# A change to a kernel

A Trainium2 kernel in raw Bass. Each change is traced through the code before it is run; then its result is given, and at the end why.

## The inputs

From the reference program:

~~~python
D_MODEL = 1024
BATCH = 1
SEQ = 256
DEPTH = 1
N_META = 16
N_HEADS = 16
N_KV_HEADS = 4
HEAD_DIM = 64
Q_PER_KV = N_HEADS // N_KV_HEADS
Q_DIM = N_HEADS * HEAD_DIM
KV_DIM = N_KV_HEADS * HEAD_DIM
WINDOW = 128
ATT_BLOCK = 128
N_BUCKETS = 32
MAX_DISTANCE = 128
SSM_EXPAND = 2
D_INNER = SSM_EXPAND * D_MODEL
SSM_HEAD_DIM = 64
N_SSM_HEADS = D_INNER // SSM_HEAD_DIM
N_GROUPS = 4
HEADS_PER_GROUP = N_SSM_HEADS // N_GROUPS
D_STATE = 128
CONV_WIDTH = 4
CONV_DIM = D_INNER + 2 * N_GROUPS * D_STATE
CHUNK = 128
DT_MIN = 0.001
DT_MAX = 0.1
N_EXPERTS = 32
TOP_K = 4
D_FF = D_MODEL
SWIGLU_ALPHA = 1.702
SWIGLU_LIMIT = 7.0
MOE_BLOCK = 256
N_BRANCHES = 2
EPS = 1e-5
IN_SIZES = (Q_DIM, KV_DIM, KV_DIM, D_INNER, CONV_DIM, N_SSM_HEADS, N_BRANCHES * D_MODEL)
IN_DIM = sum(IN_SIZES)
kernel_name = "hybrid_swa_ssd_moe_block"
_drawn_inputs = setup_inputs
def setup_inputs(seed: int = 0) -> dict:
    key = jax.random.key(seed)
    ks = jax.random.split(key, 24)
    def nrm(k, shape, scale):
        return jax.random.normal(k, shape, jnp.float32) * scale
    def gain(k, shape):
        return 1.0 + nrm(k, shape, 0.02)
    dt0 = jnp.exp(jax.random.uniform(ks[8], (DEPTH, N_SSM_HEADS), jnp.float32)
                  * (math.log(DT_MAX) - math.log(DT_MIN)) + math.log(DT_MIN))
    return {
        "x": nrm(ks[0], (BATCH, SEQ, D_MODEL), 1.0),
        "meta_tokens": nrm(ks[1], (N_META, D_MODEL), 1.0),
        "rel_bias": nrm(ks[2], (N_BUCKETS, N_HEADS), 0.5),
        "norm_mix_g": gain(ks[3], (DEPTH, D_MODEL)),
        "w_in": nrm(ks[4], (DEPTH, D_MODEL, IN_DIM), D_MODEL ** -0.5),
        "attn_sinks": nrm(ks[5], (DEPTH, N_HEADS), 0.5),
        "conv_w": nrm(ks[6], (DEPTH, CONV_WIDTH, CONV_DIM), CONV_WIDTH ** -0.5),
        "conv_b": nrm(ks[7], (DEPTH, CONV_DIM), 0.01),
        "dt_bias": dt0 + jnp.log(-jnp.expm1(-dt0)),
        "a_log": jnp.log(jax.random.uniform(ks[9], (DEPTH, N_SSM_HEADS), jnp.float32, 1.0, 16.0)),
        "d_skip": gain(ks[10], (DEPTH, N_SSM_HEADS)),
        "ssm_norm_g": gain(ks[11], (DEPTH, D_INNER)),
        "w_attn_br": nrm(ks[12], (DEPTH, Q_DIM, D_MODEL), Q_DIM ** -0.5),
        "w_ssm_br": nrm(ks[13], (DEPTH, D_INNER, D_MODEL), D_INNER ** -0.5),
        "w_out": nrm(ks[14], (DEPTH, D_MODEL, D_MODEL), D_MODEL ** -0.5),
        "norm_ffn_g": gain(ks[15], (DEPTH, D_MODEL)),
        "w_router": nrm(ks[16], (DEPTH, D_MODEL, N_EXPERTS), D_MODEL ** -0.5),
        "b_router": nrm(ks[17], (DEPTH, N_EXPERTS), 0.01),
        "w_exp_in": nrm(ks[18], (DEPTH, N_EXPERTS, D_MODEL, 2 * D_FF), D_MODEL ** -0.5),
        "b_exp_in": nrm(ks[19], (DEPTH, N_EXPERTS, 2 * D_FF), 0.01),
        "w_exp_out": nrm(ks[20], (DEPTH, N_EXPERTS, D_FF, D_MODEL), D_FF ** -0.5),
        "b_exp_out": nrm(ks[21], (DEPTH, N_EXPERTS, D_MODEL), 0.01),
        "norm_final_g": gain(ks[22], (D_MODEL,)),
    }
def setup_inputs(seed=0):
    import zlib
    import numpy as np
    out = dict(_drawn_inputs(seed))
    spreads = {}
    factors = {'attn_sinks': 8.0, 'b_exp_in': 8.0, 'b_exp_out': 8.0, 'norm_final_g': 2.83}
    for name, (base, spread) in spreads.items():
        noise = np.random.default_rng([zlib.crc32(name.encode()), seed]).standard_normal(out[name].shape)
        drawn = base * np.exp(spread * noise) if base else spread * noise
        out[name] = jnp.asarray(drawn.astype(out[name].dtype))
    for name, factor in factors.items():
        out[name] = (out[name] * factor).astype(out[name].dtype)
    return out
~~~

## The kernel

This version passes the check below. Parts that the changes do not touch are left out, as marked.

~~~python
import math
from contextlib import ExitStack
import numpy as np
import concourse.bass as bass
from concourse import mybir
F32 = mybir.dt.float32
BF16 = mybir.dt.bfloat16
U32 = mybir.dt.uint32
I32 = mybir.dt.int32
ALU = mybir.AluOpType
ACT = mybir.ActivationFunctionType
AX = mybir.AxisListType.X
P = 128
D = 1024
KT = D // P
# ... lines 16 to 29 left out
CAP = 64
PASSES = SEQ // CAP
# ... lines 32 to 63 left out
    def link(self, ins):
        self.n += 1
        ins.then_inc(self.sem, 1)
        self.eng.wait_ge(self.sem, self.base + self.n)
def hybrid_layer(nc, x, meta, rel, g_mix, w_in, sinks, conv_w, conv_b, dt_bias, a_log, d_skip, g_ssm,
                 w_att, w_ssm, w_out, g_ffn, w_rt, b_rt, w1, b1, w2, b2, g_fin, c_sq, c_oh, out):
    ctx = ExitStack()
    with ctx:
# ... lines 72 to 74 left out
            return ctx.enter_context(nc.semaphore(name))
        ring = sb("ring", [P, SLOTS, SLOT])
        squares = sb("squares", [P, 5, P])
        ident, tri_le, tri_gt, ones, iota2 = (squares[:, i, :] for i in range(5))
        wdt = sb("wdt", [P, KT, SH])
        wrt = sb("wrt", [P, KT, E])
        rows = sb("rows", [P, 2, P])
        cols = sb("cols", [P, 152])
        col_cw, col_cb = cols[:, 0:96], cols[:, 96:120]
        col_gmix, col_gffn, col_gssm = cols[:, 120:128], cols[:, 128:136], cols[:, 136:152]
        dtb, alog, dskip, brt = (sb(n, [P, 32]) for n in ("dtb", "alog", "dskip", "brt"))
        sink_nat, sink_p = sb("sink_nat", [P, HEADS]), sb("sink_p", [P, HEADS])
        half_neg = sb("half_neg", [P, 8])
        ssq, rstd = sb("ssq", [P, 8]), sb("rstd", [P, 8])
        dts = sb("dts", [P, 7, 96])
        dt, aa, ncum = dts[:, 0, :], dts[:, 1, :], dts[:, 5, :]
        decays = sb("decays", [P, 3, 3, SH])
        stats = sb("stats", [P, 6, 4])
        tab = sb("tab", [NB + 1, 2, HEADS])
        arena = sb("arena", [P, 25408])
        def at(off, *shape, dt=F32):
            n = int(np.prod(shape))
            words = n if dt != BF16 else n // 2
            v = arena[:, off:off + words]
            if dt != F32:
                v = v.bitcast(dt)
            if len(shape) == 1:
                return v
            names = "abcd"[:len(shape)]
            return v.rearrange(f"p ({' '.join(names)}) -> p {' '.join(names)}",
                               **{names[i]: shape[i] for i in range(len(shape))})
        uT = at(0, KT, NT)
        yaT = at(2176, KT, SEQ)
        bT, cT = at(4224, G, NT), at(5312, G, NT)
        xTC = at(6400, 2, DI)
        bTC = at(10496, 2, G * NS)
        R = 11520
        qT = at(R, KT, SEQ)
        kT = at(R + 2048, KV // 2, NT)
        vTC = at(R + 3136, 3, KV * HD)
        toep = at(R + 3904, HEADS, LK)
        xin = at(R + 3904, 3, D)
        dtT = at(6400, NT)
        cumT = at(6400, 2, BLK)
        logit = at(R + 10560, 2, 2, LK)
        ohs = at(R + 10560, 2, VL)
        avec = at(R + 11360, 2, VL)
        pT = at(R + 12224, 2, 640)
        zy = at(R, 2, DI)
        hst = at(R + 4096, G, HPG * HD)
        S0 = R + 6144
        spare = ring[:, FSLOTS:SLOTS - 2, :].rearrange("p s w -> p (s w)")
        def spare_at(off, a, b):
            return spare[:, off:off + a * b].rearrange("p (a b) -> p a b", a=a)
        xpre, cv, sg = spare_at(0, 2, 276), spare_at(552, 2, NT), spare_at(1096, 2, NT)
        xs = spare_at(1640, 3, NT)
        xm, xdec0 = spare[:, 2456:2968], spare[:, 2968:3480]
        ztmp = spare_at(2 * SLOT, 2, 512)
        cumbc = at(S0, 2, HPG, BLK)
        em = at(S0 + 2048, 2, HPG, BLK)
        smask = at(S0 + 4096, BLK)
        xdt = at(S0 + 4352, 2, HPG, HD)
        xdec = at(S0 + 5376, HPG, HD)
        ysum = at(S0 + 5888, HPG, HD)
        sq_scratch = at(R + 12544, 512)
        yT = at(S0, 16, SEQ)
        mT = at(0, KT, SEQ)
        gsig = ring[:, SLOTS - 2:SLOTS, :].rearrange("p s (a b) -> p (s a) b", b=512)
        gmul = at(R + 12288, 2, 512)
        gffn4 = at(2176, 256)
# ... lines 145 to 156 stand in the diff
        lg, mk, left, off, expl = (router_words[:, 64 * i:64 * i + 64].rearrange("p (c e) -> p c e", c=2) for i in range(5))
        gsel0 = router_words[:, 320:448].rearrange("p (c n) -> p c n", c=2)
        usel = at(R + 4096, KT, CAP)
        hT = at(R + 4608, 2, 2, P)
# ... lines 161 to 167 stand in the diff
        ident3 = at(SM + 256, 40)
        ofl = at(SM + 296, 8)
        maskb = at(SM + 304, 2, E, dt=BF16)
        tri_lt_b, ones_b = at(SM + 336, P, dt=BF16), at(SM + 400, P, dt=BF16)
        topv, negm, wsum = at(SM + 464, 2, 8), at(SM + 480, 2, 1), at(SM + 484, 2, 1)
        def ring_pair(j):
            return ring[:, 2 * j:2 * j + 2, :].rearrange("p s w -> p (s w)")
        even_bufs = [at(6400, BUF), ring_pair(4), at(R, BUF), at(R + 6144, BUF), ring_pair(1), ring_pair(5)]
        odd_bufs = [ring_pair(3), ring_pair(2), ring_pair(0), at(0, BUF)]
        DOUBLED = range(len(odd_bufs))
        gfin, fin = odd_bufs[0][:, 0:D], odd_bufs[0][:, D:3 * D].rearrange("p (c d) -> p c d", c=2)
        bank = [ctx.enter_context(nc.psum_tensor(f"bank{i}", [P, 512], F32)) for i in range(8)]
        bias_rows = nc.dram_tensor("bias_rows", (HEADS, 2, VL), F32, kind="Internal").ap()
        cum_rows = nc.dram_tensor("cum_rows", (G, 2, HPG, BLK), F32, kind="Internal").ap()
        slot_loaded = [sem(f"slot_loaded{i}") for i in range(SLOTS)]
        slot_used = sem("slot_used")
        even_loaded = [sem(f"even_loaded{i}") for i in range(PARTS)]
        odd_loaded = [sem(f"odd_loaded{i}") for i in DOUBLED]
        const_in, vec_in, row_in, rel_in = (sem(n) for n in ("const_in", "vec_in", "row_in", "rel_in"))
        x_in, ident_in = [sem(f"x_in{c}") for c in range(3)], sem("ident_in")
        xT_ready, uT_even, uT_odd, warm_set, pads_set, last_ssq, last_rstd, meta_ready = (sem(n) for n in (
            "xT_ready", "uT_even", "uT_odd", "warm_set", "pads_set", "last_ssq", "last_rstd", "meta_ready"))
        toep_out, toep_in, xres_in, b1_in, b1_spread, b2_in, gfin_in, out_done = (sem(n) for n in (
            "toep_out", "toep_in", "xres_in", "b1_in", "b1_spread", "b2_in", "gfin_in", "out_done"))
        dve_chain, act_chain = sem("dve_chain"), sem("act_chain")
        zeros_set, sq_done, ssq_ready, rstd_ready, un_ready, acc_final, tail_chain = (sem(n) for n in (
            "zeros_set", "sq_done", "ssq_ready", "rstd_ready", "un_ready", "acc_final", "tail_chain"))
        tile_ready, tile_saved = sem("tile_ready"), sem("tile_saved")
        rows_T, cols_saved, tab_ready, avec_ready, avec_saved = (sem(n) for n in (
            "rows_T", "cols_saved", "tab_ready", "avec_ready", "avec_saved"))
        cumT_saved, cum_out, cumbc_ready, cumbc_in = sem("cumT_saved"), sem("cum_out"), sem("cumbc_ready"), [sem(f"cumbc_in{i}") for i in range(2)]
        a_ready, cum_ready, decay_ready, alog_exp, nabs_ready, dt_exp = (sem(n) for n in (
            "a_ready", "cum_ready", "decay_ready", "alog_exp", "nabs_ready", "dt_exp"))
        qk_ready, logit_done, max_ready, exp_ready, p_ready, pt_ready, ptm_saved, ptb_saved, pv_ready, ya_saved = (
            sem(n) for n in ("qk_ready", "logit_done", "max_ready", "exp_ready", "p_ready", "pt_ready",
                             "ptm_saved", "ptb_saved", "pv_ready", "ya_saved"))
        conv_ready, csig_ready, xs_ready, tr_ready, tr_saved, xdec0_ready, st0_ready, st0_saved, z_ready, z_saved = (
            sem(n) for n in ("conv_ready", "csig_ready", "xs_ready", "tr_ready", "tr_saved", "xdec0_ready",
                             "st0_ready", "st0_saved", "z_ready", "z_saved"))
        cb_ready, e_ready, m_ready, y_ready, y_done, yn_ready = (sem(n) for n in (
            "cb_ready", "e_ready", "m_ready", "y_ready", "y_done", "yn_ready"))
        y_read = sem("y_read")
        gate_ready, gate_saved, branch_used, gsig_ready, m_done, h_ready, h_done = (sem(n) for n in (
            "gate_ready", "gate_saved", "branch_used", "gsig_ready", "m_done", "h_ready", "h_done"))
        u2_ready, u2_saved, u2_last_saved, lg_ready, b2_cleared, topexp_in, topexp_ready, mask_ready, rank_ready, u_ready = (
            sem(n) for n in ("u2_ready", "u2_saved", "u2_last_saved", "lg_ready", "b2_cleared", "topexp_in", "topexp_ready",
                             "mask_ready", "rank_ready", "u_ready"))
        wo_half, gat_half, usel_half = sem("wo_half"), sem("gat_half"), sem("usel_half")
        b1_ready, flag_ready, hid_ready = sem("b1_ready"), sem("flag_ready"), sem("hid_ready")
        g_ready, gat_ready, s2_ready, s2_saved, usel_ready, glu_ready, esig_ready, hs_ready, hT_ready, hT_saved = (
            sem(n) for n in ("g_ready", "gat_ready", "s2_ready", "s2_saved", "usel_ready", "glu_ready",
                             "esig_ready", "hs_ready", "hT_ready", "hT_saved"))
        b_ready, gw_ready, ye_saved, last_sc_ready, fin_ready = (sem(n) for n in (
            "b_ready", "gw_ready", "ye_saved", "last_sc_ready", "fin_ready"))
        def cols_of(w, c0, kt=KT, k0=0, n=256):
            return w[k0 * P:(k0 + kt) * P, c0:c0 + n].rearrange("(k p) c -> p k c", p=P)
        def slot_view(s, *shape):
            names = "abc"[:len(shape)]
            return ring[:, s, 0:int(np.prod(shape))].rearrange(
                f"p ({' '.join(names)}) -> p {' '.join(names)}", **{names[i]: shape[i] for i in range(len(shape))})
        chunks = []
        def add(*parts):
            chunks.append(parts)
            return len(chunks) - 1
        K8 = (lambda s: slot_view(s, KT, 256))
        K4 = (lambda s: slot_view(s, 4, 512))
        ckv = [add((K4, cols_of(w_in, COL_K, kt=4, k0=4 * h, n=512))) for h in range(2)]
        cq = [[add((K4, cols_of(w_in, COL_Q + 512 * j, kt=4, k0=4 * h, n=512))) for h in range(2)] for j in range(2)]
        cg = [[add((K8, cols_of(w_in, COL_G + D * gi + 256 * dp))) for gi in range(2)] for dp in range(4)]
        conv_tiles = [16 + i for i in range(8)] + list(range(16))
# ... lines 238 to 257 left out
        loaded_at, seen, before, held = [], [0] * SLOTS, [], [None] * SLOTS
# ... lines 259 to 295 left out
        def cum_of(it):
            return bass.AP(cum_rows.tensor, it * HPG * BLK, [[0, P], [1, HPG * BLK]])
# ... lines 298 to 314 left out
        def expert_sources(e, ahead=0):
            one = bass.ds(e, 1)
# ... lines 317 to 322 left out
        def _(sp):
# ... lines 324 to 400 left out
            sp.dma_start(gfin, bass.AP(g_fin.tensor, 0, [[0, P], [1, D]])).then_inc(gfin_in, 16)
# ... lines 402 to 406 left out
        def _(pool):
# ... lines 408 to 421 left out
            for dst, src, n in ((dtb, dt_bias, SH), (alog, a_log, SH), (dskip, d_skip, SH), (brt, b_rt, E),
                                (sink_nat, sinks, HEADS)):
                pool.dma_start(dst[:, :], bass.AP(src.tensor, 0, [[0, P], [1, n]])).then_inc(vec_in, 16)
# ... lines 425 to 430 left out
            def toeplitz(x0, half, n):
                return bass.AP(bias_rows.tensor, half * VL + x0, [[1, P], [2 * VL, HEADS], [1, n]])
# ... lines 433 to 448 left out
            for n in range(1, 7):
# ... lines 450 to 458 left out
                if n == 4:
# ... lines 460 to 462 left out
                    for half in range(2):
                        pool.dma_start(ysb[CAP * half:CAP * half + E, :], b2[:, 512 * half:512 * half + 512]).then_inc(b2_in, 16)
        @block.scalar
        def _(act):
# ... lines 467 to 474 left out
            for c, r in ((0, META), (1, P), (2, P)):
                act.wait_ge(x_in[c], 16)
                squared(sc.activation(uT.rearrange("p k n -> p (k n)")[0:r, 0:D], xin[0:r, c, :], ACT.Square,
# ... lines 478 to 637 left out
            def h_square(c, n):
                act.wait_ge(h_done, n + 1 if c == 0 else 3 + 2 * n)
                squared(sc.activation(squared_out, acc[:, c, 512 * n:512 * n + 512], ACT.Square,
# ... lines 641 to 647 left out
            def u_norm(c):
                act.wait_ge(u2_ready, 2 if c == 0 else 5)
                act.wait_ge(rstd_ready, 4 + c)
                sc.activation(acc[:, c, :], acc[:, c, :], ACT.Copy, scale=rstd[:, 4 + c:5 + c]).then_inc(u_ready, 1)
# ... lines 652 to 670 left out
            def expert(t):
                for half in range(2):
                    act.wait_ge(glu_ready, t * 2 + half + 1)
                    sc.activation(sig[:, half, :], glu[:, half, :], ACT.Sigmoid, scale=ALPHA).then_inc(esig_ready, 1)
# ... lines 675 to 691 left out
            for i in range(4):
                act.wait_ge(last_sc_ready, i + 1)
                squared(sc.activation(glu.rearrange("p a b -> p (a b)"), bank[i][:, :], ACT.Square,
                                      accum_out=ssq[:, i:i + 1]), 15 + i + 1)
        @block.vector
        def _(dve):
# ... lines 698 to 710 left out
            done(v.tensor_scalar(ssq[:, 0:2], ssq[:, 0:2], 1.0 / D, EPS, ALU.mult, ALU.add), ssq_ready, 1)
            dve.wait_ge(sq_done, 3)
            done(v.tensor_scalar(ssq[:, 2:3], ssq[:, 2:3], 1.0 / D, EPS, ALU.mult, ALU.add), last_ssq, 1)
# ... lines 714 to 753 left out
            def att_max(t):
# ... lines 755 to 768 left out
                ch.link(v.tensor_tensor(stats[:, 2, :].rearrange("p (h n) -> p h n", n=2), sk, mx, ALU.subtract))
# ... lines 770 to 896 left out
                    group_scale(0)
                if it == 5:
                    group_norm(0)
            group_scale(1)
            group_norm(1)
            ch.link(v.tensor_tensor(tri_lt_b, tri_le, ident, ALU.subtract))
            ch.link(v.tensor_copy(ones_b, ones))
            ch.link(v.memset(pos, -1.0))
            ch.link(v.memset(wtok, 0.0))
            ch.link(v.memset(ident3, 0.0))
            for i in range(3):
                ch.link(v.tensor_copy(ident3[E * i:E * i + E, 0:E], ident[E * i:E * i + E, E * i:E * i + E]))
            dve.wait_ge(gsig_ready, 8)
            for d in range(8):
                if d == 6:
                    dve.wait_ge(b1_in, 16)
                    ch.link(v.tensor_copy(b1all[0:E, :], b1raw[0:E, :]))
                    ch.link(v.tensor_tensor(b1raw[0:E, :], b1raw[0:E, :], b1all[0:E, :], ALU.subtract))
                    ch.link(v.tensor_copy(b1mid[0:E, :], b1raw[0:E, :]))
                    ch.link(v.tensor_tensor(b1raw[0:E, :], b1raw[0:E, :], b1mid[0:E, :], ALU.subtract))
                    done(v.tensor_copy(b1lo[0:E, :], b1raw[0:E, :]), b1_ready, 1)
                dve.wait_ge(branch_used, branch_done(d // 2))
                ch.link(v.tensor_tensor(gmul[:, d % 2, :], gsig[:, d, :], bank[d % 4][:, :], ALU.mult))
                done(v.tensor_tensor(mT[:, d, :], gmul[:, d % 2, 0:256], gmul[:, d % 2, 256:512], ALU.add), m_done, d + 1)
            def h_save(c, s0, s1, count):
                n = s0 // 2
                done(v.tensor_copy(acc[:, c, :].rearrange("p (s k q) -> p s q k", s=4, k=2)[:, s0:s1, :, :],
                                   bank[2 * c + n][:, 256 * (s0 % 2):256 * (s0 % 2) + 256 * (s1 - s0)].rearrange(
                                       "p (s q k) -> p s q k", s=s1 - s0, k=2)), h_done, count)
            def h_scale(c):
                dve.wait_ge(sq_done, 11 + 2 * c + 2)
                ch.link(v.tensor_tensor(ssq[:, 4 + c:5 + c], ssq[:, 2 * c:2 * c + 1], ssq[:, 2 * c + 1:2 * c + 2], ALU.add))
                done(v.tensor_scalar(ssq[:, 4 + c:5 + c], ssq[:, 4 + c:5 + c], 1.0 / D, EPS, ALU.mult, ALU.add), ssq_ready, 4 + c)
            def choose(c):
                dve.wait_ge(lg_ready, c + 1)
                dve.wait_ge(rstd_ready, 4 + c)
                ch.link(v.scalar_tensor_tensor(lg[:, c, :], bank[4 + 2 * c][:, 0:E], rstd[:, 4 + c:5 + c], brt[:, :],
                                               ALU.mult, ALU.add))
                ch.link(v.max(topv[:, c, :], lg[:, c, :]))
                ch.link(v.tensor_scalar(negm[:, c, :], topv[:, c, 0:1], -1.0, None, ALU.mult))
                ch.link(v.memset(topv[:, c, 4:8], 3e38))
                ch.link(v.match_replace(left[:, c, :], topv[:, c, :], lg[:, c, :], -3e38))
                done(v.tensor_tensor(maskb[:, c, :], lg[:, c, :], left[:, c, :], ALU.not_equal), mask_ready, c + 1)
                ch.link(v.tensor_tensor(mk[:, c, :], lg[:, c, :], left[:, c, :], ALU.not_equal))
            dve.wait_ge(h_ready, 1)
            h_save(0, 0, 2, 1)
            h_save(0, 2, 4, 2)
            h_scale(0)
            dve.wait_ge(h_ready, 2)
            h_save(1, 0, 2, 3)
            choose(0)
            dve.wait_ge(h_ready, 3)
            h_save(1, 2, 3, 4)
            h_save(1, 3, 4, 5)
            h_scale(1)
            dve.wait_ge(u2_ready, 5)
            v.tensor_tensor(u2T[:, 6:8, :], bank[5][:, 256:512].rearrange("p (k n) -> p k n", k=2),
                            col_gffn[:, 6:8].unsqueeze(2).to_broadcast([P, 2, P]), ALU.mult).then_inc(u2_last_saved, 1)
            choose(1)
            done(v.tensor_scalar(off, mk, -1000.0, 1000.0, ALU.mult, ALU.add), topexp_in, 1)
            dve.wait_ge(rank_ready, 1)
            ch.link(v.tensor_tensor(pos[:, :, 0:E], bank[5][:, 0:64].rearrange("p (c e) -> p c e", c=2), off, ALU.add))
            for c in range(2):
                ins = v.tensor_scalar(gsel0[:, c, :], iota2[:, 0:CAP], pos[:, c, 0:1], None, ALU.is_equal)
            ins.then_inc(g_ready, 1)
            dve.wait_ge(topexp_ready, 1)
            ch.link(v.tensor_tensor(expl, expl, mk, ALU.mult))
            ch.link(v.tensor_reduce(wsum, expl, AX, ALU.add))
            ch.link(v.reciprocal(wsum, wsum))
# ... lines 966 to 972 stand in the diff
            def slot_weights(col, n):
                dve.wait_ge(s2_ready, n)
                for c in range(2):
                    ins = v.tensor_scalar(gwt[:, c, :], iota2, pos[:, c, bass.ds(col, 1)], wtok[:, c, bass.ds(col, 1)],
                                          ALU.is_equal, ALU.mult)
                ins.then_inc(gw_ready, 1)
            def usel_save(n):
                dve.wait_ge(gat_ready, n + 1)
                v.tensor_tensor(usel, bank[7][:, :].rearrange("p (k s) -> p k s", k=KT),
                                col_gffn.unsqueeze(2).to_broadcast([P, KT, CAP]), ALU.mult).then_inc(usel_ready, 1)
            def expert(t, e, b):
                for half in range(2):
                    if half == 0:
                        dve.wait_ge(hid_ready, t + 1)
                    else:
                        dve.wait_ge(slot_used, t * PARTS + 4)
                    hv = bank[4 + half][:, :].rearrange("p (f two) -> p f two", two=2)
                    done(v.tensor_scalar(glu[:, half, :], hv[:, :, 0], LIMIT, None, ALU.min), glu_ready, t * 2 + half + 1)
                    ch.link(v.tensor_scalar(lin[:, half, :], hv[:, :, 1], -LIMIT, LIMIT, ALU.max, ALU.min))
                    ch.link(v.scalar_tensor_tensor(lin[:, half, :], lin[:, half, :], 1.0, glu[:, half, :], ALU.add, ALU.mult))
                    dve.wait_ge(esig_ready, t * 2 + half + 1)
                    v.tensor_tensor(hsw[:, half, :], lin[:, half, :], sig[:, half, :], ALU.mult).then_inc(hs_ready, 1)
                usel_save(t + b + 1)
# ... lines 996 to 1006 stand in the diff
                bias_row(0)
                if b is None:
                    ch.link(v.memset(gwt, 0.0))
                    w2x = gwt.rearrange("p c (h s) -> p c h s", h=2)[:, :, :, 0:E]
                    v.tensor_copy(w2x, wtok[:, :, 0:E].unsqueeze(2).to_broadcast([P, 2, 2, E])).then_inc(gw_ready, 1)
                    ch.link(v.tensor_reduce(ofl[:, 1:2], bank[5][:, 64:96], AX, ALU.max))
                    done(v.tensor_scalar(ofl[:, 0:1].bitcast(I32), ofl[:, 1:2], float(CAP), None, ALU.is_gt), flag_ready, 1)
                if b is None:
                    dve.wait_ge(gat_half, 1)
                    done(v.tensor_tensor(usel[:, 0:4, :], bank[6][:, 0:256].rearrange("p (k s) -> p k s", k=4),
                                            col_gffn[:, 0:4].unsqueeze(2).to_broadcast([P, 4, CAP]), ALU.mult), usel_half, 1)
# ... lines 1018 to 1025 stand in the diff
                slot_weights(0, 1 if b is None else b * E + 1)
            PER = 4
            first_of_pass(None)
            base = ch.n
            with dve.Fori(0, E) as t:
                ch.base, ch.n = t * PER + base, 0
                expert(t, t, 0)
                assert ch.n == PER
            ch.base, ch.n = 0, base + E * PER
            more = dve.value_load(ofl[0:1, 0:1].bitcast(I32), min_val=0, max_val=1)
            with dve.If(more):
                after = ch.n
                EXTRA = 1
                with dve.Fori(0, PASSES - 1) as b:
                    ch.base, ch.n = b * (EXTRA + E * PER) + after, 0
                    dve.wait_ge(gw_ready, b * EXP + (EXP + 1))
                    ch.link(v.tensor_scalar(pos, pos, -float(CAP), None, ALU.add))
                    first_of_pass(b + 1)
                    assert ch.n == EXTRA
                    v.memset(ofl[:, 3:4], 0.0)
                    with dve.Fori(0, E) as e:
                        ch.base = b * (EXTRA + E * PER) + (e * PER + (after + EXTRA))
                        ch.n = 0
                        expert(b * E + e + E, e, b + 1)
            tail = Chain(dve, tail_chain)
            tail.link(v.memset(ofl[:, 2:3], 0.0))
            dve.wait_ge(gfin_in, 16)
            for c in range(2):
                dve.wait_ge(sq_done, 15 + 2 * c + 2)
                tail.link(v.tensor_tensor(ssq[:, 4 + c:5 + c], ssq[:, 2 * c:2 * c + 1], ssq[:, 2 * c + 1:2 * c + 2], ALU.add))
                done(v.tensor_scalar(ssq[:, 4 + c:5 + c], ssq[:, 4 + c:5 + c], 1.0 / D, EPS, ALU.mult, ALU.add), ssq_ready, 6 + c)
                dve.wait_ge(rstd_ready, 6 + c)
                for n in range(2):
                    ins = v.scalar_tensor_tensor(fin[:, c, 512 * n:512 * n + 512], bank[2 * c + n][:, :], rstd[:, 4 + c:5 + c],
                                                 gfin[:, 512 * n:512 * n + 512], ALU.mult, ALU.mult)
                ins.then_inc(fin_ready, 1)
        @block.tensor
        def _(pe):
            tn = nc.tensor
            def mm(o, lhsT, rhs, first, last):
                return tn.matmul(o, lhsT, rhs, start=first, stop=last, skip_group_check=True)
            def keep_busy(n):
                for _ in range(n):
                    mm(bank[0][:, :], pT[:, 0, 0:P], pT[:, 0, P:P + 512], True, True)
            pe.wait_ge(warm_set, 1)
            keep_busy(6)
            pe.wait_ge(ident_in, 16)
            pe.wait_ge(row_in, 5 * 16)
            tn.transpose(bank[4][:, 0:120], rows[0:120, 0, :], ident[0:120, 0:120])
            tn.transpose(bank[4][:, 128:152], rows[0:24, 1, :], ident[0:24, 0:24])
            for k in range(2):
                ins = tn.transpose(bank[4][:, 160 + 4 * k:164 + 4 * k], gffn4[0:4, k::2], ident[0:4, 0:4])
            ins.then_inc(rows_T, 1)
            def bias_table():
                pe.wait_ge(tab_ready, 1)
                mm(bank[5][0:HEADS, 0:VL], tab[0:NB + 1, 1, :], ohs[0:NB + 1, 0, :], True, True)
                mm(bank[6][0:HEADS, 0:VL], tab[0:NB + 1, 1, :], ohs[0:NB + 1, 1, :], True, True).then_inc(avec_ready, 1)
            def tile(p):
                if p >= 4:
                    pe.wait_ge(tile_saved, p - 3)
                return bank[p % 4]
            def ready(ins):
                ins.then_inc(tile_ready, 1)
            spans = ((0, META), (META, META + BLK), (META + BLK, NT))
            keep_busy(2)
            pe.wait_ge(un_ready, 2)
            pe.wait_ge(meta_ready, 1)
            for k in range(KT):
                if k == 5:
                    pe.wait_ge(cols_saved, 1)
# ... lines 1096 to 1102 left out
            def project(p, ns, w, cols_n):
                b = tile(p)
                for k in range(KT):
# ... lines 1106 to 1111 left out
                    ins = mm(b[:, 0:cols_n], w(k), uT[:, k, NT - cols_n:NT], k == 0, k == KT - 1)
# ... lines 1113 to 1117 left out
            for c, (t0, t1) in enumerate(spans):
                b = tile(T_V + c)
                for k in range(KT):
                    ins = mm(b[0:t1 - t0, 0:256], uT[:, k, t0:t1], wkv[k // 4][:, k % 4, 256:512], k == 0, k == KT - 1)
                ready(ins)
            for i in range(8):
                if i == 4:
                    b = tile(T_DT)
                    pe.wait_ge(vec_in, 7 * 16)
                    for k in range(KT):
                        ins = mm(b[0:SH, 0:NT], wdt[:, k, :], uT[:, k, :], k == 0, k == KT - 1)
# ... lines 1129 to 1131 left out
                for k in range(KT):
                    if k % 4 == 0:
                        arrived(pe, cq[i // 4][k // 4])
                    for f in range(2):
                        ins = mm(b[HD * f:HD * f + HD, 0:SEQ], wq[k // 4][:, k % 4, f, i % 4, :], uT[:, k, META:NT], k == 0, k == KT - 1)
# ... lines 1137 to 1145 left out
            def att_qk(t):
                if t >= 1:
                    pe.wait_ge(logit_done, 2 * t)
                for queries, k1, c0 in ((slice(0, BLK), NT, 0), (slice(BLK, SEQ), META + BLK, NT)):
                    for half in range(2):
                        r = slice(HD * half, HD * half + HD)
                        ins = mm(bank[half][:, c0:c0 + k1], qT[r, t, queries], kT[r, t // 4, 0:k1], True, True)
# ... lines 1153 to 1166 left out
            def att_pv(t):
# ... lines 1168 to 1171 left out
                for half in range(2):
                    h = 2 * (t // 4) + half
                    o, vv = bank[7][64 * half:64 * half + 64, :], vTC[:, :, HD * h:HD * h + HD]
                    mm(o[:, 0:SEQ], vv[:, 0, :], pT[:, half, 384:640], True, False)
                    mm(o[:, 0:SEQ], vv[:, 1, :], pT[:, half, 0:256], False, False)
                    ins = mm(o[:, BLK:SEQ], vv[:, 2, :], pT[:, half, 256:384], False, True)
                ins.then_inc(pv_ready, 1)
            def gate_half(h):
# ... lines 1180 to 1185 left out
                for k in range(KT):
                    ins = mm(bank[2 + d % 2][:, 256 * gi:256 * gi + 256], wg[:, k, P * (d % 2):P * (d % 2) + P],
# ... lines 1188 to 1196 left out
            for i, m in enumerate((tri_le, tri_gt, ones)):
                ins = mm(bank[7][:, 96 * i:96 * i + 96], m, aa, True, True)
            for c in range(2):
                ins = mm(bank[6][0:SH, BLK * c:BLK * c + BLK], aa[:, SH * (c + 1):SH * (c + 2)], tri_le, True, True)
# ... lines 1201 to 1227 left out
            def state0(g):
# ... lines 1229 to 1231 left out
                mm(st0_bank[g][:, :], bTC[:, 0, P * g:P * g + P], xdec0, True, True).then_inc(st0_ready, 1)
            def z_tile(it):
# ... lines 1234 to 1237 left out
                for h in range(2):
                    wz = slot_view(cz[g][h] % FSLOTS, 4, 512)
                    arrived(pe, cz[g][h])
                    for k in range(4):
                        kk = 4 * h + k
                        ins = mm(z_bank(it)[:, :], uT[:, kk, t0:t0 + BLK], wz[:, k, :], kk == 0, kk == KT - 1)
                ins.then_inc(z_ready, 1)
            def ssd_cb(it):
# ... lines 1246 to 1251 left out
                mm(cb_bank(it), bT[:, g, t0:t0 + BLK], cT[:, g, t0:t0 + BLK], True, True).then_inc(cb_ready, 1)
# ... lines 1253 to 1269 left out
            def ssd_y(it):
# ... lines 1271 to 1279 left out
                mm(bank[6][:, :], cT[:, g, t0:t0 + BLK], hst[:, g, :], True, True)
                for h in range(HPG):
                    q = h // 2
                    ins = mm(bank[2 + h // 4][:, P * (h % 4):P * (h % 4) + P], em[:, it % 2, h, :],
                             xdt[:, it % 2, 2 * q:2 * q + 2, :], True, True)
                if c == 0:
                    ins = mm(bank[7][:, :], bTC[:, 1, P * g:P * g + P], xdec, True, True)
# ... lines 1287 to 1299 left out
            def branch(j, halves=(0, 1)):
# ... lines 1301 to 1304 left out
                for d in (2 * dp + h for h in halves):
                    if bi == 0 and d >= 4:
                        pe.wait_ge(m_done, d - 3)
                    for k in range(KT):
                        rhs = yaT[:, k, :] if bi == 0 else yT[:, 8 * (bi - 1) + k, :]
                        ins = mm(bank[d % 4][:, c0:c0 + 256], wb[:, k, P * (d % 2):P * (d % 2) + P], rhs,
# ... lines 1311 to 1330 left out
            def w_out_part(c, i, ns):
                wo = slot_view(slot_of[co[i]], 2, 1024)
                for n in ns:
                    for k in range(2):
                        ins = mm(bank[2 * c + n][:, :], mT[:, 2 * i + k, BLK * c:BLK * c + BLK],
                                 wo[:, k, 512 * n:512 * n + 512], False, i == 3 and k == 1)
                return ins
            def residual(c):
                for n in range(2):
                    pe.wait_ge(m_done, 5 + 2 * c + n)
                    mm(bank[2 * c + n][:, :], ident, xres[:, c, 512 * n:512 * n + 512], True, False)
            def ffn_transposes(c, ks, saved):
                pe.wait_ge(h_done, saved)
                for k in ks:
                    b = bank[5 if c and k >= 6 else 4 + 2 * c + k // 4]
                    ins = tn.transpose(b[:, P * (k % 4):P * (k % 4) + P], acc[:, c, P * k:P * k + P], ident)
                ins.then_inc(u2_ready, 1)
            def keep_busy(n):
                for _ in range(n):
                    mm(bank[4][:, :], b1all[0:3 * E, 0:P], b1all[0:3 * E, 0:512], True, True)
            def router(c, ks):
                for k in ks:
                    ins = mm(bank[4 + 2 * c][:, 0:E], u2T[:, k, :], wrt[:, k, :], k == 0, k == KT - 1)
                return ins
            pe.wait_ge(xres_in, 16)
            for c in range(2):
                residual(c)
                for i in range(2):
                    arrived(pe, co[i])
                    ins = w_out_part(c, i, range(2))
            ins.then_inc(wo_half, 1)
            pe.wait_ge(m_done, 8)
            for i in range(2, 4):
                arrived(pe, co[i])
                ins = w_out_part(0, i, range(2))
            ins.then_inc(h_ready, 1)
            w_out_part(1, 2, (0,))
            ffn_transposes(0, range(4), 1)
            ffn_transposes(0, range(4, 8), 2)
            w_out_part(1, 3, (0,)).then_inc(h_ready, 1)
            w_out_part(1, 2, (1,))
            pe.wait_ge(u2_saved, 2)
            router(0, range(KT)).then_inc(lg_ready, 1)
            ffn_transposes(1, range(4), 3)
            w_out_part(1, 3, (1,)).then_inc(h_ready, 1)
            pe.wait_ge(u2_saved, 3)
            router(1, range(4))
            ffn_transposes(1, (4, 5), 4)
            ffn_transposes(1, (6, 7), 5)
            pe.wait_ge(b1_spread, 32)
            pe.wait_ge(mask_ready, 1)
            keep_busy(4)
            pe.wait_ge(u2_saved, 4)
            router(1, (4, 5))
            pe.wait_ge(u2_last_saved, 1)
            router(1, (6, 7)).then_inc(lg_ready, 1)
            keep_busy(8)
            pe.wait_ge(mask_ready, 2)
            mm(bank[5][:, 0:E], tri_lt_b, maskb[:, 0, :], True, True)
            mm(bank[5][:, E:2 * E], ones_b, maskb[:, 0, :], True, False)
            mm(bank[5][:, E:2 * E], tri_lt_b, maskb[:, 1, :], False, True)
            mm(bank[5][:, 2 * E:3 * E], ones_b, maskb[:, 0, :], True, False)
            mm(bank[5][:, 2 * E:3 * E], ones_b, maskb[:, 1, :], False, True).then_inc(rank_ready, 1)
            keep_busy(3)
            def gather_first():
                pe.wait_ge(u_ready, 2)
                pe.wait_ge(g_ready, 1)
                for k in range(KT):
                    for c in range(2):
                        ins = mm(bank[6 + k // 4][:, CAP * (k % 4):CAP * (k % 4) + CAP], acc[:, c, P * k:P * k + P], gsel0[:, c, :], c == 0, c == 1)
                    if k == 3:
                        ins.then_inc(gat_half, 1)
                ins.then_inc(gat_ready, 1)
# ... lines 1404 to 1413 stand in the diff
                for c in range(2):
                    ins = tn.transpose(bank[6][:, P * c:P * c + P], gwt[:, c, :], ident)
                ins.then_inc(s2_ready, 1)
            def scatter(n):
                pe.wait_ge(ye_saved, n + 1)
                pe.wait_ge(s2_saved, n + 1)
                for c in range(2):
                    for half in range(2):
                        r = slice(CAP * half, CAP * half + CAP)
                        ins = mm(bank[2 * c + half][:, :], s2[r, P * c:P * c + P], ysb[r, :], False, True)
                return ins
            def expert(t, b, pair, odd):
                pe.wait_ge(b_ready, t + b + 1)
                bv = b1all.rearrange("p (h m c r) -> p h m c r", h=2, c=2, r=4)
                for half in range(2):
                    for c in range(2):
                        mm(bank[4 + half][64 * c:64 * c + 64, :], bsel[0:3 * E, :], bv[0:3 * E, half, :, c, :], True, False)
                pe.wait_ge(usel_ready, t + b + 1)
                for i in range(4):
                    expert_arrived(pe, i, t, pair, odd)
                    w = expert_buf(i, odd)[0].rearrange("p (k h m c r) -> p k h m c r", k=2, h=2, c=2, r=4)
                    for half in range(2):
                        for kk in range(2):
                            k = 2 * i + kk
                            for c in range(2):
                                ins = mm(bank[4 + half][64 * c:64 * c + 64, :], usel[:, k, :], w[:, kk, half, :, c, :],
                                         False, k == KT - 1)
                        if i == 3 and half == 0:
                            ins.then_inc(hid_ready, 1)
                    ins.then_inc(slot_used, 1)
                gather_wait = t * 1 + b * 2 + 1
                gather(gather_wait)
                pe.wait_ge(b2_in, 32)
                scatter(t)
                weight_transposes(t + b + 1)
                for half in range(2):
                    pe.wait_ge(hs_ready, t * 2 + half + 1)
                    for q in range(2):
                        ins = tn.transpose(bank[4 + half][:, P * q:P * q + P], hsw[:, half, q::2], ident)
                    ins.then_inc(hT_ready, 1)
                pe.wait_ge(s2_saved, t + 2)
                for half in range(2):
                    pe.wait_ge(hT_saved, t * 2 + half + 1)
                    expert_arrived(pe, 4 + half, t, pair, odd)
                    w = expert_buf(4 + half, odd)[0].rearrange("p (c q n) -> p c q n", c=2, q=2)
                    for c in range(2):
                        for q in range(2):
                            for n in range(2):
                                ins = mm(bank[6][64 * n:64 * n + 64, :], hT[:, half, q, 64 * c:64 * c + 64],
                                         w[:, c, q, 512 * n:512 * n + 512],
                                         half == 0 and c == 0 and q == 0, half == 1 and c == 1 and q == 1)
                    ins.then_inc(slot_used, 1)
            gather_first()
            pe.wait_ge(usel_half, 1)
            weight_transposes(0)
            pe.wait_ge(b1_spread, 32)
            pe.wait_ge(flag_ready, 1)
            with pe.Fori(0, E // 2) as pair:
                for odd in range(2):
                    expert(pair * 2 + odd, 0, pair, odd)
            more = pe.value_load(ofl[0:1, 0:1].bitcast(I32), min_val=0, max_val=1)
            with pe.If(more):
                with pe.Fori(0, PASSES - 1) as b:
                    gather(b * G_PASS + G_PASS)
                    with pe.Fori(0, E // 2) as pair:
                        for odd in range(2):
                            expert(b * E + pair * 2 + (E + odd), b + 1, b * (E // 2) + pair + E // 2, odd)
                pe.wait_ge(ye_saved, PASSES * E + 1)
                pe.wait_ge(s2_saved, PASSES * E + 1)
            pe.wait_ge(ye_saved, E + 1)
            pe.wait_ge(s2_saved, E + 1)
            for c in range(2):
                for half in range(2):
                    r = slice(CAP * half, CAP * half + CAP)
                    mm(bank[2 * c + half][:, :], s2[r, P * c:P * c + P], ysb[r, :], False, True).then_inc(last_sc_ready, 1)
def kernel(**inputs):
    import concourse.bacc as bacc
    from concourse.bass_utils import run_bass_kernel_spmd
    flat = {
        "x": inputs["x"].reshape(SEQ, D), "meta": inputs["meta_tokens"], "rel": inputs["rel_bias"],
        "g_mix": inputs["norm_mix_g"].reshape(D), "w_in": inputs["w_in"][0], "sinks": inputs["attn_sinks"].reshape(-1),
# ... lines 1495 to 1502 left out
    squares = np.stack([i[:, None] == i[None, :], i[:, None] <= i[None, :], i[:, None] > i[None, :],
                        np.ones((P, P)), np.broadcast_to(i % CAP, (P, P))], axis=1).astype(np.float32)
# ... lines 1505 to 1512 left out
    args["out"] = nc.dram_tensor("out_0", (SEQ, D), F32, kind="ExternalOutput").ap()
    hybrid_layer(nc, **args)
    r = run_bass_kernel_spmd(nc, [arrays], core_ids=[0])
    return r.results[0]["out_0"].reshape(1, SEQ, D)
~~~

## The check

Each version is built for the chip and then run in the instruction-level simulator with its race detector on. The run must end, and the outputs must be finite and agree with the reference within bounds. A version can fail by a data race, a semaphore race, a deadlock, NaN or inf, wrong values, a read of memory that it has not written, or a refusal by the build. The simulator fills memory that was never written with NaN and refuses most reads of bytes that still belong to an earlier tile.

## Change 1, to the kernel above

~~~diff
--- before.py
+++ after.py
@@ -145,12 +145,11 @@
         acc = xres = at(4224, 2, D)
         squared_out = at(R + 4096, 512)
         u2T = at(R + 12288, KT, P)
-        upart = at(R + 10240, 3, 2, D, dt=BF16)
         b1raw = at(R + 10240, 2 * FF)
         b1all = at(10496, 2 * FF, dt=BF16)
         b1mid, b1lo = at(R + 4096, 2 * FF, dt=BF16), at(R + 5120, 2 * FF, dt=BF16)
         ysb = at(R + 5632, 512)
-        glu, sig = at(4736, 2, 256), at(4224, 2, 256)
+        glu, sig = at(R + 10240, 2, 256), at(R + 10752, 2, 256)
         s2 = wdt[:, :, :].rearrange("p k h -> p (k h)")
         gwt = rows[:, :, :]
         router_words = dts[:, :, :].rearrange("p a b -> p (a b)")
@@ -161,7 +160,6 @@
         lin = hsw = at(R + 5120, 2, 256)
         SM = R + 13312
         xT_bank = [0, 1, 2, 3, 7, 4, 2, 3]
-        gsel = at(SM, 2, CAP, dt=BF16)
         bsel = at(SM + 64, CAP, dt=BF16)
         pos = at(SM + 96, 2, 40)
         wtok = at(SM + 176, 2, 40)
@@ -966,7 +964,7 @@
             ch.link(v.tensor_tensor(wtok[:, :, 0:E], expl, wsum.to_broadcast([P, 2, E]), ALU.mult))
             def slots_of(col):
                 for c in range(2):
-                    ins = v.tensor_scalar(gsel[:, c, :], iota2[:, 0:CAP], pos[:, c, bass.ds(col, 1)], None, ALU.is_equal)
+                    ins = v.tensor_scalar(gsel0[:, c, :], iota2[:, 0:CAP], pos[:, c, bass.ds(col, 1)], None, ALU.is_equal)
                 ins.then_inc(g_ready, 1)
             def bias_row(col):
                 v.tensor_copy(bsel[0:3 * E, :], ident3[0:3 * E, bass.ds(col, 1)].to_broadcast([3 * E, CAP])).then_inc(b_ready, 1)
@@ -996,11 +994,6 @@
                 slots_of(e + 2)
                 bias_row(e + 1)
                 slot_weights(e + 1, t + 2)
-            def split_u(c):
-                ch.link(v.tensor_copy(upart[:, 0, c, :], acc[:, c, :]))
-                for part in range(1, 3):
-                    ch.link(v.tensor_tensor(acc[:, c, :], acc[:, c, :], upart[:, part - 1, c, :], ALU.subtract))
-                    ch.link(v.tensor_copy(upart[:, part, c, :], acc[:, c, :]))
             def first_of_pass(b):
                 if b is not None:
                     slots_of(0)
@@ -1018,8 +1011,6 @@
                     dve.wait_ge(gat_ready, 1)
                     v.tensor_tensor(usel[:, 4:8, :], bank[7][:, 0:256].rearrange("p (k s) -> p k s", k=4),
                                     col_gffn[:, 4:8].unsqueeze(2).to_broadcast([P, 4, CAP]), ALU.mult).then_inc(usel_ready, 1)
-                    for c in range(2):
-                        split_u(c)
                 else:
                     usel_save(b * EXP)
                 slots_of(1)
@@ -1404,10 +1395,8 @@
             def gather(n):
                 pe.wait_ge(g_ready, n + 1)
                 for k in range(KT):
-                    for part in range(3):
-                        for c in range(2):
-                            ins = mm(bank[7][:, CAP * k:CAP * k + CAP], upart[:, part, c, P * k:P * k + P],
-                                     gsel[:, c, :], part == 0 and c == 0, part == 2 and c == 1)
+                    for c in range(2):
+                        ins = mm(bank[7][:, CAP * k:CAP * k + CAP], acc[:, c, P * k:P * k + P], gsel0[:, c, :], c == 0, c == 1)
                 ins.then_inc(gat_ready, 1)
             def weight_transposes(n):
                 pe.wait_ge(gw_ready, n + 1)
~~~

### Trace

1. Hunks in order.
- Allocations: `upart` (R+10240, 3072 words) goes. `glu` moves from 4736 to R+10240 and `sig` from 4224 to R+10752, 512 words each. `gsel` at SM goes.
- `slots_of`: it now writes fp32 `gsel0` (`router_words` 320:448).
- DVE: `split_u` and its two calls go.
- PE `gather`: bank 7 now gets two matmuls per k, from `acc` and `gsel0`, in place of six from `upart` and `gsel`.

2. Addresses. R = 11520. `acc` is 4224..6272. New `glu` is R+10240..R+10752 and new `sig` is R+10752..R+11264. What else lives there in the expert phase? The matmul view of a weight buffer is k=2, h=2, c=2, r=4 with 128 columns, which gives BUF = 4096 words. The arena buffers are then 6400..10496, R..R+4096, R+6144..R+10240 and 0..4096. The third ends exactly where `glu` begins, and the last ends below `acc`. `usel` is R+4096..4608, `hT` ..5120, `lin` ..5632 and `ysb` ..6144. `b1all` is 10496..11520. `bsel`, `pos` and `wtok` are above SM = R+13312. No live tile overlaps.

3. Earlier users of `glu` and `sig` bytes. `b1raw` covers R+10240..R+12288 on partitions 0:E. Its last access is the `b1lo` copy, under `done(..., b1_ready, 1)` on the DVE, long before the experts. Does the spread DMA read `b1raw`? Its issuing lines are left out. `b1_spread` reaching 32 means two transfers, which fits `b1mid` and `b1lo`, and PE waits `b1_spread` 32 before `gather_first`. `hid_ready`, which precedes the first `glu` write, therefore follows the spread in any case.

4. The attention tiles `logit`, `ohs` and `avec` overlap on all partitions. They are finished before h is formed: PE reads precede `hid_ready` on an in-order queue, and ACT reads precede the `u_ready` increments that `gather_first` waits for. The DVE reaches `glu` only after `dve.wait_ge(hid_ready, t + 1)`. ACT writes `sig` after `act.wait_ge(glu_ready, ...)`. Both engines are therefore behind the old users.

5. Does `acc` survive until the last gather? Writers are the `xres` load, `h_save`, `u_norm` (ACT Copy) and formerly `split_u`, `glu` and `sig`. The last three are gone from these bytes. `u_norm(0)` and `u_norm(1)` raise `u_ready` to 2, and `gather_first` holds at `pe.wait_ge(u_ready, 2)`. Every later gather is on PE after that. In the extra passes `acc` is still intact. The tail puts `gfin` and `fin` in a ring pair, and the ACT Square scratch `glu` is now away from `acc`.

6. Overwrite of `gsel0`. The first write raises `g_ready` to 1, and `gather_first` reads it and raises `gat_ready` to 1. In `first_of_pass(None)` the DVE passes `dve.wait_ge(gat_ready, 1)` before `slots_of(1)`. That is the line that now matters, because formerly the new slots went to another buffer. The increment is on the last matmul, and the Trainium skill's tensor engine page says matmuls complete in program order, so all reads of `gsel0` are over.

7. First trip, t=0: PE `gather(1)` waits `g_ready` 2 (from `slots_of(1)`), then `gat_ready` becomes 2. The DVE runs `usel_save(1)`, waits `gat_ready` 2, then `slots_of(2)` raises `g_ready` to 3. Middle trip, t=15: `gather(16)` needs 17; the DVE waits `gat_ready` 17 before `slots_of(17)`, which makes `g_ready` 18. Last, t=31: `gather(32)` needs 33, the DVE waits 33, then writes column 33 for `g_ready` 34. Column 33 is within the 40 of `pos` and is filled with -1. The writes always follow the read.

8. Extra passes. `gather` increments `g_ready` nothing, so for b=0 `slots_of(0)` makes it 35. The `G_PASS` value is in unseen lines; neither its use nor the increment count per pass changes. Column 33's write is unread and followed by linked DVE work (`pos` subtract), so the rewrite is ordered. The wait in `usel_save(b * EXP)` still precedes `slots_of(1)`.

9. Are the bytes of `gsel0` free? `router_words` has 7*96 = 672 words. `lg`, `mk`, `left`, `off` and `expl` fill 0..320, and `gsel0` is 320..448. The old users of `dts` belong to the SSM phase, and the DVE write for the passing first gather already goes to this tile after them. No printed expert line touches `dts`.

10. Chain counts. `split_u` made 2 * 5 = 10 links. `base = ch.n` is read after `first_of_pass(None)`, so it falls by 10 by itself. In the extra pass the link count before `assert ch.n == EXTRA` is the one `pos` subtract, unchanged, and PER stays 4. Does another engine wait on `dve_chain` with a fixed number past this point? No printed line does.

11. Did those ten links order anything else? Around them stand the `usel[:, 4:8]` write, read by PE after `usel_ready`, and `slots_of(1)`, which reads `pos`, linked earlier. `slot_weights` waits `s2_ready`, and `wtok` was linked. The `ofl` flag uses `done`. The next `usel` write waits `gat_ready` 2, behind expert 0's reads of `usel`. Nothing leaned on the removed links.

12. Matmul legality and bits: `acc` [P,128] fp32 and `gsel0` [P,64] fp32 have one dtype, the same pair that `gather_first` uses. Output is 64 columns at CAP*k, filling 512 words of bank 7. For each k, start on c=0 clears the bank's bits per the Trainium skill's PSUM page; earlier k groups are already complete, so only their bits go and data stays. c=1 adds on its own columns. Bank 7's previous contents were read by the DVE before `usel_ready`, which PE waits for before this gather.

13. Values: the one-hot fp32 product selects rows of `acc` directly, where before three bf16 parts were summed. `col_gffn` is applied afterwards in `usel_save`, as before. Slots without a token get zeros.

14. Weighing. The riskiest new accesses are the reuse of `gsel0` while the first gather may read it, closed by `dve.wait_ge(gat_ready, 1)`, and keeping `acc` live through the loop, closed by the move of `glu` and `sig` to bytes no weight buffer reaches. What remains is a wait or DMA in unprinted lines. The forecast is that the version passes.

Verdict before the run: it passes the check (chance of passing: 92 in 100).

### Result

The version passed the check. It also gave the right result on a Trainium2 chip.

## Why change 1 passed

A near version failed with a data race:

~~~text
RaceCondition: Single-core race (core 0)
WRITE(arena) without proper synchronization with prior op READ(arena) which is PE instruction #1277, but this WRITE is only synchronized with PE instructions through #1272.
Prior Instruction I-4805 :  PE Matmult wait:S[g_ready]>=R[PE_tmp_4802] out=[dt.float32@bank7_set:[[512, 128], [1, 64]]] in=[dt.float32@dts_set+320:[[672, 128], [1, 64]], dt.float32@arena_set+4224:[[25408, 128], [1, 128]]] start_tensor_calc=True stop_tensor_calc=False tile_size=(128, 128) tile_position=(0, 0) 
[cut]
~~~

From that version to this one:

~~~diff
--- before.py
+++ after.py
@@ -146,10 +146,9 @@
         squared_out = at(R + 4096, 512)
         u2T = at(R + 12288, KT, P)
-        upart = at(R + 10240, 3, 2, D, dt=BF16)
         b1raw = at(R + 10240, 2 * FF)
         b1all = at(10496, 2 * FF, dt=BF16)
         b1mid, b1lo = at(R + 4096, 2 * FF, dt=BF16), at(R + 5120, 2 * FF, dt=BF16)
         ysb = at(R + 5632, 512)
-        glu, sig = at(4736, 2, 256), at(4224, 2, 256)
+        glu, sig = at(R + 10240, 2, 256), at(R + 10752, 2, 256)
         s2 = wdt[:, :, :].rearrange("p k h -> p (k h)")
         gwt = rows[:, :, :]
@@ -162,5 +161,4 @@
         SM = R + 13312
         xT_bank = [0, 1, 2, 3, 7, 4, 2, 3]
-        gsel = at(SM, 2, CAP, dt=BF16)
         bsel = at(SM + 64, CAP, dt=BF16)
         pos = at(SM + 96, 2, 40)
~~~

`gather` now reads `acc` (4224..6272) once per expert, so `acc` must stay intact throughout the loop. The place most easily broken is the scratch of the activation step, and `glu, sig = at(R + 10240, 2, 256), at(R + 10752, 2, 256)` keeps it off those bytes: 21760..22784.

The near version had `sig` at 4224..4736 and `glu` at 4736..5248, both inside `acc`. Its message names a PE read of `arena_set+4224`, 128 words, with `dts_set+320` (`gsel0`), start true and stop false: k=0, c=0 of `gather`. The message does not name the writer. It is likely the ACT Sigmoid into `sig[:, 0, :]`, the only one of the two tiles that covers 4224..4352.

The counts fit. `hid_ready` is raised on the last half-0 matmul of i=3, which would be #1272. Four half-1 matmuls follow, and #1277 is the gather's first. ACT reaches Sigmoid through `glu_ready`, and so through `hid_ready`, which says nothing about #1277. Even with that read ordered, `sig` would destroy part of `acc` for later experts (not run).

The deciding rule comes from the message: a write must be synchronized with the earlier read of the same bytes. In the passing version, no printed write in the expert loop touches `acc`.

The trace in hindsight. The forecast was right. Steps 2 and 5 decided it: new addresses clear of the live tiles, and the list of writers of `acc`.

Step 4 is false in "`logit`, `ohs` and `avec` overlap": `avec` starts at R+11360, above the end of `sig` at R+11264. It also omits `smask` (R+10240..R+10368) and `xdt` (R+10496..R+11520), which do overlap and are older users.

Step 9 is false in "No printed expert line touches `dts`": `slots_of(e + 2)` writes `gsel0`, which lies there at 320..448.

Steps 3, 8 and 14 left doubts on unprinted lines: the spread DMA, `G_PASS` and other waits. The passing check settles them for the run made. It does not show whether the extra passes ran.

To carry over. When a loop starts to read a source tile directly in place of a saved copy, list every scratch tile that aliases the source, and check which semaphore, if any, orders each scratch write after the new reads and whether later trips still need the bytes.
